# A change to a kernel

A Trainium2 kernel in raw Bass. Each change is traced through the code before it is run; then its result is given, and at the end why.

## The inputs

From the reference program:

~~~python
D_MODEL = 1024
BATCH = 1
SEQ = 128
DEPTH = 2
DEC_BATCH = 1
DEC_SEQ = 128
PAST_LEN = 128
F32 = jnp.float32
GRID_W = 64
HEAD_DIM = 64
HEADS_PER_GROUP = D_MODEL // (4 * HEAD_DIM)
MIX_WIDTH = 4 * HEADS_PER_GROUP * HEAD_DIM
WIN_HEADS = HEADS_PER_GROUP
WIN_KV_HEADS = WIN_HEADS // 2
WINDOW = 128
BLOCK = 128
DIFF_HEADS = HEADS_PER_GROUP
DIFF_HALF = HEAD_DIM // 2
MLA_HEADS = HEADS_PER_GROUP
MLA_Q_RANK = 3 * D_MODEL // 16
MLA_KV_RANK = D_MODEL // 8
MLA_NOPE = HEAD_DIM
MLA_ROPE = HEAD_DIM // 2
MLA_VDIM = HEAD_DIM
NA_HEADS = HEADS_PER_GROUP
NA_ROWS = 8
NA_COLS = 16
D_FF = ((8 * D_MODEL // 3 + 127) // 128) * 128
N_EXPERTS = 8
TOP_K = 2
D_FF_EXPERT = 7 * D_MODEL // 2
ROPE_THETA = 10000.0
EPS = 1e-6
NEG_INF = -1e30
DENSE_KEY_LIMIT = 2048
Q_BLOCK = 128
IN_WIDTH = sum(IN_SIZES)
kernel_name = 'hybrid_diffusion_parallel_heads_step'
~~~

The reference program's inputs, by name, type and shape:

~~~text
x_prompt: float32 [1, 128, 1024]
x_sample: float32 [1, 128, 1024]
cache_win_k: float32 [1, 2, 2, 128, 64]
cache_win_v: float32 [1, 2, 2, 128, 64]
cache_diff_k: float32 [1, 2, 4, 128, 64]
cache_diff_v: float32 [1, 2, 4, 128, 64]
cache_mla_ckv: float32 [1, 2, 128, 128]
cache_mla_kpe: float32 [1, 2, 128, 32]
cache_na_k: float32 [1, 2, 4, 128, 64]
cache_na_v: float32 [1, 2, 4, 128, 64]
c: float32 [1, 1024]
c_ctx: float32 [1024]
w_ada: float32 [2, 1024, 6144]
b_ada: float32 [2, 6144]
norm_mix_pre: float32 [2, 1024]
norm_mix_post: float32 [2, 1024]
norm_ffn_pre: float32 [2, 1024]
norm_ffn_post: float32 [2, 1024]
w_in: float32 [2, 1024, 2400]
w_o: float32 [2, 1024, 1024]
win_sink: float32 [2, 4]
diff_lq1: float32 [2, 32]
diff_lk1: float32 [2, 32]
diff_lq2: float32 [2, 32]
diff_lk2: float32 [2, 32]
diff_subln: float32 [2, 64]
mla_q_norm: float32 [2, 192]
mla_kv_norm: float32 [2, 128]
mla_wuq: float32 [2, 192, 384]
mla_wukv: float32 [2, 128, 512]
na_rpb: float32 [2, 4, 15, 31]
ffn_w_gate: float32 [1, 1024, 2816]
ffn_w_up: float32 [1, 1024, 2816]
ffn_w_down: float32 [1, 2816, 1024]
moe_router: float32 [1, 1024, 8]
moe_w_gate: float32 [1, 8, 1024, 3584]
moe_w_up: float32 [1, 8, 1024, 3584]
moe_w_down: float32 [1, 8, 3584, 1024]
~~~

## The kernel

This version passes the check below. Parts that the changes do not touch are left out, as marked.

~~~python
import math
from contextlib import ExitStack
import numpy as np
import concourse.bass as bass
from concourse import mybir
F32 = mybir.dt.float32
F32R = mybir.dt.float32r
I32 = mybir.dt.int32
ALU = mybir.AluOpType
ACT = mybir.ActivationFunctionType
AX = mybir.AxisListType.X
P = 128
D = 1024
# ... lines 14 to 22 left out
NE = 8
# ... lines 24 to 32 left out
CAP = P
QA, KA, VA, QB, KB, VB, CQ, CKV, KPE, QD, KD, VD = 0, 256, 384, 512, 768, 1024, 1280, 1472, 1600, 1632, 1888, 2144
C_ID, C_UP, C_ONE, C_IOTA, C_ANTI, C_MASK = 0, 128, 256, 384, 512, 640
# ... lines 36 to 67 left out
        for half, pos in ((0, i // GRID_W), (1, i % GRID_W)):
# ... lines 69 to 78 left out
def stream():
    units = []
    ffn = [("ffn", 0, n) for n in range(3 * NFF)]
    def ada(l, *ns):
        return [("ada", l, n) for n in ns]
    for l in range(DEPTH):
        win = [("win", l, n) for n in range(2 * NWIN)]
        wo = [("wo", l, n) for n in range(4)]
        if l == 0:
# ... lines 88 to 99 stand in the diff
SPLIT = [u for u in STREAM if u[0] != "ada"]
AT = {u: r for r, u in enumerate(STREAM)}
FFN_U = SPLIT.index(("ffn", 0, 0))
# ... lines 103 to 109 stand in the diff
    if c < 9:
# ... lines 111 to 129 left out
def wo_u(l, j):
    return SPLIT.index(("wo", l, 0)) + 2 * j
# ... lines 132 to 139 left out
def program(nc, ins, outs):
# ... lines 141 to 144 left out
    with ExitStack() as ctx:
# ... lines 146 to 164 left out
        x_hi = sb("x_hi", [P, 2, D], F32R)
        probs_all = nc.alloc_sbuf_tensor_at("probs", [P, 2, 2, 4, 256], F32, offset=x_hi_at)
        x_lo = sb("x_lo", [P, 2, D], F32R)
# ... lines 168 to 185 left out
        pos = sb("pos", [P, 2, 2, NE + 1])
        comb = sb("comb", [P, 2, NE + 1])
        flag = sb("flag", [P, 1], I32)
# ... lines 189 to 209 left out
        acc = [region[:, 6144 + D * s:6144 + D * (s + 1)] for s in range(2)]
# ... lines 211 to 226 left out
        ps = ctx.enter_context(nc.psum_tensor("ps", [P, 8, 512], F32))
# ... lines 228 to 240 left out
        ada_used, row_evac, mod_ready = sem("ada_unit_used"), sem("row_evac"), sem("mod_ready")
        win_mm0, y_mm0 = sem("win_s0_done"), sem("y_s0_done")
        nsq, nrs, nxn, nT, nhi, nlo = (sem(n) for n in ("norm_sq", "norm_rstd", "norm_rows", "norm_T", "norm_hi", "norm_lo"))
# ... lines 244 to 256 left out
        psq, prs, gb, gbs, x_upd = (sem(n) for n in ("post_sq", "post_rstd", "gate_bcast", "gate_bcast_sbuf", "x_updated"))
        f_sil, f_h, f_T, f_hi, f_lo = (sem(n) for n in ("ffn_silu", "ffn_h", "ffn_hT", "ffn_h_hi", "ffn_h_lo"))
        r_mm, r_rowT, r_row, r_diff, r_exp, r_pos, r_ready = (sem(n) for n in ("rt_logits", "rt_rows", "rt_rows_evac", "rt_diff", "rt_exp", "rt_pos", "rt_ready"))
        m_pick, m_gath, m_xhi, m_xlo, m_pw, m_bT, m_back = (sem(n) for n in ("moe_pick", "moe_gather", "moe_x_hi", "moe_x_lo", "moe_pick_w", "moe_back_T", "moe_back"))
        m_sil, m_h, m_T, m_hi, m_lo = (sem(n) for n in ("moe_silu", "moe_h", "moe_hT", "moe_h_hi", "moe_h_lo"))
# ... lines 262 to 343 left out
        def _(sp):
            def slot_free(r):
# ... lines 346 to 348 left out
                if before is None:
                    sp.wait_ge(lo_done, r - NRAW - MOE_R + MOE_U + 1)
                elif before[0] == "ada":
                    sp.wait_ge(ada_used, ada_end(*before[1:]))
                else:
                    sp.wait_ge(lo_done, SPLIT.index(before) + 1)
# ... lines 355 to 434 left out
            sp.wait_ge(r_ready, 1)
# ... lines 436 to 445 left out
        def _(pool):
            steps = [0]
            def link(i):
                steps[0] += 1
                i.then_inc(pool_step, 1)
                pool.wait_ge(pool_step, steps[0])
# ... lines 452 to 467 left out
            def post_half(l, s):
                o = 24 + 3 * (4 * l + s)
                pool.wait_ge(psq, sq_count(l, 0, s, 0))
                link(pool.tensor_scalar(stat[:, 120 + o // 3:121 + o // 3], stat[:, o:o + 1], D * EPS, None, ALU.add))
# ... lines 472 to 517 left out
            for l in range(DEPTH):
# ... lines 519 to 525 left out
                for s in range(2):
# ... lines 527 to 530 left out
                    link(pool.tensor_scalar(stat[:, o + 3:o + 4], stat[:, o + 1:o + 2], 1.0 / P, EPS, ALU.mult, ALU.add))
# ... lines 532 to 538 left out
                    rstd(stat[:, o + 8:o + 12], stat[:, o:o + 4], HD * EPS, drs)
# ... lines 540 to 545 stand in the diff
                    post_rstd(l, 0, s)
# ... lines 547 to 553 left out
            def rows_of_experts():
                pool.wait_ge(m_h, 1)
                for i in range(3):
                    pool.dma_start(y_dram[P * i:P * i + P, :], acc[i % 2]).then_inc(m_rows, 16)
                for s in range(2):
                    pool.wait_ge(r_row, s + 1)
                    pool.dma_start(h_dram[P * s:P * s + P, :], hrow[s]).then_inc(m_hrow, 16)
                pool.wait_ge(m_idx, 1)
                pool.wait_ge(m_hrow, 32)
# ... lines 563 to 569 stand in the diff
                            pool.wait_ge(m_rows, 48 + 16 * (e - 2))
                        pool.wait_ge(m_y0, e - 1)
                        pool.indirect_dma_start(y_dram, bass.IndirectOffsetOnAxis(ap=to_row[:, e - 2:e - 1], axis=0), y_row, None,
                                                compute_op=ALU.add).then_inc(m_rows, 16)
                pool.wait_ge(m_rows, 48 + 16 * (NE - 2))
                pool.wait_ge(m_y0, NE - 1)
                pool.indirect_dma_start(y_dram, bass.IndirectOffsetOnAxis(ap=to_row[:, NE - 2:NE - 1], axis=0), y_row, None,
                                        compute_op=ALU.add).then_inc(m_rows, 16)
                pool.wait_ge(m_rows, 48 + 16 * (NE - 1))
                for s in range(2):
                    pool.dma_start(acc[s], y_dram[P * s:P * s + P, :]).then_inc(m_sum, 16)
# ... lines 581 to 584 left out
        def _(act):
            split = [0]
            def hi(t, c):
# ... lines 588 to 592 left out
                act.activation(split_hi(c, slice(0, width(c))), raw[:, r % NRAW, 0:width(c)], ACT.Copy).then_inc(hi_done, 1)
            def split_to(end):
                for u in range(split[0], end):
                    hi(0, u)
                split[0] = max(split[0], end)
            steps = [0]
            def link(i):
                steps[0] += 1
                i.then_inc(act_step, 1)
                act.wait_ge(act_step, steps[0])
            act.wait_ge(in_c, 32)
            act.activation(rows_s, rows_c, ACT.Silu).then_inc(cond_silu, 1)
            def rows(l, k):
                m = SECTIONS.index((l, k))
                if m >= 2:
                    act.wait_ge(col_T, m - 1)
                act.wait_ge(ada_used, ada_end(l, 4 * k + 3))
                act.activation(mrow[:, m % 2, :], row_ps(m), ACT.Copy).then_inc(row_evac, 1)
# ... lines 611 to 623 left out
            def norm_h(l, which, s):
# ... lines 625 to 627 left out
                act.wait_ge(mod_ready, SECTIONS.index((l, 3 * which + (0 if which == 0 else 1))) + 1)
# ... lines 629 to 634 left out
            def norm_hi(l, which, s):
                q = 4 * l + 2 * which + s
                for h in range(2):
                    act.wait_ge(nh[h], q + 1)
                    act.activation(x_hi[:, s, 512 * h:512 * h + 512], h_of(l, which)[s][:, 512 * h:512 * h + 512],
                                   ACT.Copy).then_inc(nhi, 1)
# ... lines 641 to 665 left out
            def post_half(l, s, j):
                q = 4 * l + s
                n = sq_count(l, 0, s, j)
                y_done(l, 0, s, j)
                if n > 1:
                    act.wait_ge(psq, n - 1)
                act.activation(junk[:, 0:512], ps[:, 2 + 2 * s + j, :], ACT.Square,
                               accum_out=stat[:, 24 + 3 * q + j:25 + 3 * q + j]).then_inc(psq, 1)
# ... lines 674 to 682 left out
            def gate_rows(l, which, s, n, b):
                act.wait_ge(gb, 2 * (4 * l + 2 * which + s) + n + 1)
                act.activation(xn[:, s, 512 * n:512 * n + 512], ps[:, b, :], ACT.Copy).then_inc(gbs, 1)
            def ffn():
# ... lines 687 to 689 left out
                def h_round(f):
                    act.wait_ge(f_T, f + 1)
                    act.activation(h_hi[:, :], ps[:, 0, :], ACT.Copy).then_inc(f_hi, 1)
# ... lines 693 to 702 left out
                for f in range(NFF - 1):
                    block(0, FFN_U + 2 + 3 * f, f, begun=f == 0)
                    if f == 7:
                        rows(1, 1)
                split[0] = FFN_U + 2 + 3 * (NFF - 1)
                split_to(FFN_U + 3 * NFF)
                split_to(win_u(1, 0) + 1)
                rows(1, 0)
                h_round(NFF - 1)
                split_to(win_u(1, 0) + 2)
            def route():
                for s in range(2):
# ... lines 715 to 729 stand in the diff
                    act.wait_ge(used, gu_end)
                    act.activation(sil, ps[:, 6, :], ACT.Silu).then_inc(m_sil, 1)
                def h_round(n):
                    act.wait_ge(m_T, n + 1)
                    act.activation(h_hi[:, :], ps[:, 0, :], ACT.Copy).then_inc(m_hi, 1)
# ... lines 735 to 747 left out
                def back_copy(e):
# ... lines 749 to 752 left out
                    act.activation(back[:, :, :], ps[:, 1, 0:256].rearrange("p (s c) -> p s c", s=2), ACT.Copy).then_inc(m_back, 1)
                def expert(e, first, last=False):
# ... lines 755 to 782 left out
                    h_round(n0 + (NJ - 1))
# ... lines 784 to 789 stand in the diff
                if not p:
                    expert(NE - 1, False, last=True)
                y_round(NE - 1, last=True)
            for l in range(DEPTH):
# ... lines 794 to 823 left out
                for j in range(NWIN):
# ... lines 825 to 828 left out
                    for dst, src in proj_copies(0, j):
                        last = act.activation(dst, src, ACT.Copy)
                    last.then_inc(win_evac[0], 1)
                    if j == NWIN - 2:
                        c_sq(0)
                        act.activation(kp4[0].rearrange("p (h d) -> p h d", h=4),
                                       proj[0][:, KPE:KPE + 32].unsqueeze(1).to_broadcast([P, 4, 32]), ACT.Copy).then_inc(kp4_ready[0], 1)
                    split_to(min(win_u(l, j) + 4, win_u(l, NWIN)))
                for k in range(len(FIRST[0])):
# ... lines 838 to 845 stand in the diff
                    if i in (0, 2, 4, 6):
# ... lines 847 to 859 stand in the diff
                split_to(wo_u(l, 0) + 4)
                for n in range(2):
                    gate_rows(l, 0, 1, n, n)
                post_half(l, 1, 0)
                act.wait_ge(out_ctx[l], NOUT)
# ... lines 865 to 888 stand in the diff
            n = act.value_load(flag[0:1, 0:1], min_val=0, max_val=2 * P)
            with act.If(n > CAP):
# ... lines 891 to 895 left out
        def _(dve):
            steps, split = [0], [0]
            def link(i):
                steps[0] += 1
                i.then_inc(dve_step, 1)
                dve.wait_ge(dve_step, steps[0])
# ... lines 902 to 907 left out
            def split_to(end):
                for u in range(split[0], end):
                    lo(0, u)
                split[0] = max(split[0], end)
# ... lines 912 to 924 left out
            def section(l, k):
                sections[0] += 1
                assert SECTIONS[sections[0] - 1] == (l, k)
                dve.wait_ge(col_T, sections[0])
                src = col_ps(l, k).rearrange("p (t i s) -> p i t s", i=2, s=2)
                def col(v):
                    return v.rearrange("p (i t) -> p i t", i=2).unsqueeze(3).to_broadcast([P, 2, 4, 2])
                def two(v):
                    return v.rearrange("p (i t) s -> p i t s", i=2)
                if k % 3 == 0:
                    dve.tensor_tensor(two(mod[:, l, k, :, :]), src, col(bcol[:, l, k, :]), ALU.add).then_inc(mod_ready, 1)
                else:
                    link(dve.tensor_tensor(two(mtmp[:, :, :]), src, col(bcol[:, l, k, :]), ALU.add))
                    g = gcol[:, {1: 0, 2: 1, 4: 2, 5: 3}[k], l, :]
                    dve.scalar_tensor_tensor(out=mod[:, l, k, :, :], in0=mtmp[:, :, :], scalar=1.0 if k % 3 == 1 else 0.0,
                                             in1=b2(g, 2), op0=ALU.add, op1=ALU.mult).then_inc(mod_ready, 1)
                dve.wait_ge(mod_ready, sections[0])
# ... lines 942 to 950 left out
            def norm_lo(l, which, s):
                q = 4 * l + 2 * which + s
                for h in range(2):
                    n = slice(512 * h, 512 * h + 512)
                    dve.wait_ge(nhi, 2 * q + h + 1)
                    dve.tensor_sub(x_lo[:, s, n], h_of(l, which)[s][:, n], x_hi[:, s, n]).then_inc(nlo, 1)
# ... lines 957 to 970 left out
            def prep(l, k):
# ... lines 972 to 975 left out
                if step == "BM":
                    mask = cst[:, C_MASK:C_MASK + P].unsqueeze(1).to_broadcast([P, 4, P])
                    dve.tensor_tensor(bm.rearrange("p (h k) -> p h k", h=4), ps[:, b, :].rearrange("p (h k) -> p h k", h=4),
                                      mask, ALU.add).then_inc(prep_evac[1], 1)
# ... lines 980 to 998 left out
            def soft_pre(l, i):
# ... lines 1000 to 1003 left out
                mx, nb = sm[:, s, 0:4], sm[:, s, 4:8]
                if it == "D" and s == 1:
# ... lines 1006 to 1011 left out
                    dve.tensor_scalar(nb, mx, -1.0, None, ALU.mult).then_inc(sm_bias, 1)
                    return
                link(dve.tensor_reduce(mx, v, AX, ALU.max))
                if it != "A":
                    dve.tensor_scalar(nb, mx, -sc, None, ALU.mult).then_inc(sm_bias, 1)
# ... lines 1017 to 1019 left out
                dve.tensor_scalar(nb, sm[:, s, 24:28], -1.0, None, ALU.mult).then_inc(sm_bias, 1)
# ... lines 1021 to 1047 left out
            def soft_out(l, i):
# ... lines 1049 to 1051 left out
                if it not in ("B0", "B1"):
                    xo = xn[:, s, O_COL[it]:O_COL[it] + 256]
                    if it == "A":
                        dve.tensor_tensor(xo.rearrange("p (h d) -> p h d", h=4), out_view(s).rearrange("p (h d) -> p h d", h=4),
                                          b2(sm[:, s, 20:24], HD), ALU.mult).then_inc(o_evac, 1)
                    else:
                        dve.tensor_tensor(xo.rearrange("p (b a d) -> p a b d", b=2, a=2), out_view(s).rearrange("p (a b d) -> p a b d", a=2, b=2),
                                          sm[:, s, 20:24].rearrange("p (a b) -> p a b", a=2).unsqueeze(3).to_broadcast([P, 2, 2, HD]),
                                          ALU.mult).then_inc(o_evac, 1)
# ... lines 1061 to 1063 left out
                dve.tensor_tensor(ob, o, b2(sm[:, s, 20:24:2], HD), ALU.mult).then_inc(o_evac, 1)
                dve.wait_ge(o_evac, n)
                if it == "B1":
# ... lines 1067 to 1069 left out
                    dve.tensor_reduce(stat[:, st:st + 4], otmp[:, :].rearrange("p (h d) -> p h d", h=4), AX,
                                      ALU.add).then_inc(dsq, 1)
            def gated(l, which, s, j=None):
                q = 4 * l + 2 * which + s
                dve.wait_ge(psq, sq_count(l, which, s, j))
                dve.wait_ge(gbs, 2 * q + 2)
# ... lines 1076 to 1081 left out
            def residual(l, which, s):
                q = 4 * l + 2 * which + s
                dve.wait_ge(prs, q + 1)
                dve.scalar_tensor_tensor(out=x[:, s, :], in0=xn[:, s, :], scalar=stat[:, 26 + 3 * q:27 + 3 * q], in1=x[:, s, :],
                                         op0=ALU.mult, op1=ALU.add).then_inc(x_upd, 1)
# ... lines 1087 to 1112 left out
            def route():
                R = [rt[:, i, :].rearrange("p (s e) -> p s e", s=2) for i in range(8)]
                col = [rt[:, 11, 2 * i:2 * i + 2] for i in range(8)]
                logit, eq, sel1, sel2, rest, mask, wt, tmp = R
                m1, t, m2, dm, ex, g1, g2, mx = col
                rev = cst[:, C_REV8:C_REV8 + 8].unsqueeze(1).to_broadcast([P, 2, NE])
                def first_max(sel, v, m):
                    link(dve.tensor_reduce(m, v, AX, ALU.max))
                    link(dve.tensor_tensor(eq, v, b2(m, NE), ALU.is_equal))
                    link(dve.tensor_tensor(eq, eq, rev, ALU.mult))
                    link(dve.tensor_reduce(t, eq, AX, ALU.max))
                    link(dve.tensor_tensor(sel, eq, b2(t, NE), ALU.is_equal))
                dve.wait_ge(r_mm, 1)
                link(dve.tensor_copy(logit, ps[:, 2, 0:16].rearrange("p (s e) -> p s e", s=2)))
# ... lines 1127 to 1154 stand in the diff
                    dve.tensor_scalar(pick[:, s, :], iota, pos[:, 1, s, bass.ds(e, 1)], None, ALU.is_equal)
                    last = dve.tensor_scalar(pickw[:, s, :], iota, pos[:, 1, s, bass.ds(e, 1)], comb[:, s, bass.ds(e, 1)],
                                             ALU.is_equal, ALU.mult)
                last.then_inc(m_pick, 1)
            def picks_of(first, end):
                for e in range(first, end):
                    for s in range(2):
                        last = dve.tensor_scalar(pick_all[:, e, s, :], cst[:, C_IOTA:C_IOTA + P], pos[:, 0, s, e:e + 1], None, ALU.is_equal)
                return last
            def slot_tables():
# ... lines 1165 to 1168 left out
                dve.tensor_scalar(from_row[:, :], val[:, :, 1], 1.0, 0.0, ALU.subtract, ALU.max)
# ... lines 1170 to 1178 stand in the diff
                    dve.wait_ge(m_sil, n + 2)
                    dve.wait_ge(used, up_end)
                    dve.tensor_mul(hid, ps[:, 7, :], sil).then_inc(m_h, 1)
# ... lines 1182 to 1184 left out
                def y_rest(e):
                    dve.wait_ge(m_y0, e + (8 * p + 1))
                    dve.scalar_tensor_tensor(out=y_lo[:, :].rearrange("p (a b) -> p a b", a=2), in0=ps[:, 2:4, :],
                                             scalar=gate if p else gates_e[:, e:e + 1],
                                             in1=y_hi[:, :].rearrange("p (a b) -> p a b", a=2), op0=ALU.mult,
                                             op1=ALU.subtract).then_inc(m_y1, 1)
# ... lines 1191 to 1197 left out
                def expert(e, first, last=False):
# ... lines 1199 to 1207 left out
                    if first and not p:
                        dve.tensor_copy(slot_in[:, :, :, 0], comb[:, :, 0:NE])
                        dve.tensor_copy(slot_in[:, :, :, 1], cst[:, C_TOK:C_TOK + 2].unsqueeze(2).to_broadcast([P, 2, NE]))
                        picks_of(1, NE).then_inc(m_pick, 1)
                    lo(7 * e, b + 6)
                    if p:
# ... lines 1214 to 1220 stand in the diff
                    h_rest(n0)
# ... lines 1222 to 1234 left out
                    if not last:
# ... lines 1236 to 1244 stand in the diff
                if not p:
# ... lines 1246 to 1248 left out
            for l in range(DEPTH):
                lam_init = 0.8 - 0.6 * math.exp(-0.3 * l)
                if l == 0:
# ... lines 1252 to 1260 left out
                    for s in range(2):
                        dve.tensor_tensor(h[s][:, 0:4, :], h[s][:, 0:4, :], b2(mod[:, 0, 0, 0:4, s], P), ALU.add).then_inc(nh[0], 1)
# ... lines 1263 to 1314 left out
                link(dve.tensor_scalar(par[:, R_SUB:R_SUB + 64], par[:, R_SUB:R_SUB + 64], (1.0 - lam_init) * math.sqrt(HD), None, ALU.mult))
                soft_pre(l, 0)
                soft_pre(l, 1)
                for i in range(10):
# ... lines 1319 to 1321 left out
                    if i + 2 < 10:
# ... lines 1323 to 1330 stand in the diff
                        n = 2 * l + s
# ... lines 1332 to 1334 left out
                        link(dve.tensor_tensor(o4, o4, b2(stat[:, st:st + 4], HD), ALU.mult))
                        dve.tensor_tensor(o4, o4, par[:, R_SUB:R_SUB + 64].unsqueeze(1).to_broadcast([P, 4, HD]),
                                          ALU.mult).then_inc(o_ready, 1)
                    if i >= 6:
                        split_to(wo_u(l, 0) + {6: 1, 7: 1, 8: 2, 9: 3}[i])
                for s in range(2):
# ... lines 1341 to 1346 stand in the diff
                split_to(wo_u(l, 2) + 2 - l)
# ... lines 1348 to 1366 stand in the diff
            n = dve.value_load(flag[0:1, 0:1], min_val=0, max_val=2 * P)
            with dve.If(n > CAP):
# ... lines 1369 to 1372 left out
            for s in range(2):
                residual(1, 1, s)
        @block.tensor
        def _(pe):
# ... lines 1377 to 1408 left out
            def ada(l, n):
                r, h, m = AT["ada", l, n], n % 2, SECTIONS.index((l, n // 4))
                if n % 4 == 0:
                    same = [i for i in range(m) if row_bank(i) == row_bank(m)]
                    if same:
                        pe.wait_ge(row_evac, same[-1] + 1)
                        if row_bank(m) == 1:
                            pe.wait_ge(mod_ready, same[-1] + 1)
                pe.wait_ge(raw_in[r % NRAW], 16 * (r // NRAW + 1))
                for kt in range(4):
                    last = pe.matmul(row_ps(m)[CG * kt:CG * kt + CG, :], cond[:, 4 * h + kt, n // 2 % 2, :],
                                     raw[:, r % NRAW, 512 * kt:512 * kt + 512], start=n % 4 == 0, stop=n % 4 == 3)
                last.then_inc(ada_used, 1)
            def columns(l, k):
                m = SECTIONS.index((l, k))
                pe.wait_ge(row_evac, m + 1)
                if m:
                    pe.wait_ge(mod_ready, m)
                for kt in range(4):
                    last = pe.matmul(col_ps(l, k)[:, 4 * kt:4 * kt + 4], mrow[:, m % 2, P * kt:P * kt + P],
                                     cst[:, C_SEL:C_SEL + 4], start=True, stop=True)
                last.then_inc(col_T, 1)
            def cols(k, n):
                return slice(n * k, n * k + n)
            def norm_T(l, which, s):
                q = 4 * l + 2 * which + s
                if q >= 2:
                    pe.wait_ge(gbs, 2 * (q - q % 2))
                for k in range(KT):
                    if k % 4 == 0:
                        pe.wait_ge(nxn, 2 * q + k // 4 + 1)
                    last = pe.transpose(ps[:, T_bank(l, which, s) + k // 4, cols(k % 4, P)], xn[:, s, cols(k, P)], ident())
                    if k % 4 == 3:
                        last.then_inc(nT, 1)
# ... lines 1443 to 1446 left out
            def gates(l, which, s, n, b):
                k = 3 * which + 2
                pe.wait_ge(mod_ready, SECTIONS.index((l, k)) + 1)
                for i in range(4):
                    last = pe.matmul(ps[:, b, cols(i, P)], mod[:, l, k, 4 * n + i, s:s + 1].to_broadcast([P, P]), ident(),
                                     start=True, stop=True)
                last.then_inc(gb, 1)
# ... lines 1454 to 1524 left out
            def item_scores(l, i):
# ... lines 1526 to 1532 left out
                def rows(n):
                    return slice(64 * (n // 2), 64 * (n // 2) + 64) if s else slice(0, P)
                for group in ((0, 2), (1, 3)) if s else ((0,), (1,), (2,), (3,)):
# ... lines 1536 to 1540 left out
                    if it == "C":
                        k = nk * KEYS["rope"]
                        for n in group:
                            last = pe.matmul(v[:, n, :], qz[rows(n), QZ["rope"], s, n, :], keys[s][rows(n), k:k + nk], start=False, stop=True)
                last.then_inc(scores, 1)
            def item_T(l, i):
# ... lines 1547 to 1550 left out
                else:
# ... lines 1552 to 1559 stand in the diff
                last.then_inc(pT, 1)
            def item_out(l, i):
# ... lines 1562 to 1581 left out
                                         start=kb == 0, stop=kb == s)
# ... lines 1583 to 1590 stand in the diff
                some(9)
# ... lines 1592 to 1603 left out
                for i in range(10):
                    item_T(l, i)
                    if i + 2 < 10:
# ... lines 1607 to 1615 stand in the diff
                pe.wait_ge(o_evac, 10 * l + 9 + s)
                for k in range(KT):
                    last = pe.transpose(o_T(s)[:, k // 4, cols(k % 4, P)], xn[:, s, cols(k, P)], ident())
# ... lines 1619 to 1624 stand in the diff
                            pe.wait_ge(o_hi, 2 * l + s + 1)
                            pe.wait_ge(o_lo, 2 * l + s + 1)
                        for h in range(2):
                            last = products_of(s, wo_u(l, j) + h, [(ps[:, 2 + 2 * s + j, :], *xcols(s, 4 * h + k), cols(k, 512),
                                                                    h == 0 and k == 0, h == 1 and k == 3) for k in range(4)])
                            if j == s == h == 0:
# ... lines 1631 to 1644 stand in the diff
                                    for s in range(2) for k in range(KT)])
# ... lines 1646 to 1658 left out
                def block(c, f):
# ... lines 1660 to 1664 left out
                    if 1 <= f <= 4:
                        pe.wait_ge(gbs, f + 3)
# ... lines 1667 to 1676 left out
                for s in range(2):
                    if s:
                        pe.wait_ge(row_evac, SECTIONS.index((0, 5)) + 1)
# ... lines 1680 to 1699 left out
            def route():
# ... lines 1701 to 1710 stand in the diff
                        last = pe.matmul(ps[:, 2, cols(s, NE)], hT[s][:, cols(k, P)], rtr[:, k, :], start=k == 0, stop=k == KT - 1)
                    if s:
                        last.then_inc(r_mm, 1)
# ... lines 1714 to 1722 stand in the diff
                for n, pair in enumerate(((up, None), (one, up), (one, one))):
                    for s, m in enumerate(pair):
# ... lines 1725 to 1730 stand in the diff
                    pe.wait_ge(m_pick, n + 3 if p else 1)
                    for k in range(KT):
# ... lines 1733 to 1744 stand in the diff
                        pe.transpose(ps[:, 1, cols(t, P)], pick_all[:, NE - 1, t, :], ident())
# ... lines 1746 to 1749 left out
                def slot_T():
                    for t in range(2):
                        pe.transpose(ps[:, 1, cols(t, P)], pick[:, t, :], ident())
# ... lines 1753 to 1760 stand in the diff
                    pe.wait_ge(m_h, n + 2)
# ... lines 1762 to 1772 left out
                def combine(e):
# ... lines 1774 to 1776 left out
                    for s in range(2):
                        for h in range(2):
                            pe.matmul(ps[:, 4 - 2 * s + h, :], back[:, s, :], y_hi[:, cols(h, 512)], start=True, stop=False)
                            last = pe.matmul(ps[:, 4 - 2 * s + h, :], back[:, s, :], y_lo[:, cols(h, 512)], start=False, stop=True)
# ... lines 1781 to 1790 stand in the diff
                        if not first:
# ... lines 1792 to 1794 left out
                    gate_up(7 * e, b + 4, 0)
                    hidden_T(n0)
                    gate_up(7 * e + 1, b, 1)
# ... lines 1798 to 1804 left out
                    with pe.Fori(2, NJ) as j:
# ... lines 1806 to 1808 left out
                        gate_up(7 * e + j, b, 1)
# ... lines 1810 to 1814 left out
                        gathered_T(e + 1)
# ... lines 1816 to 1825 stand in the diff
                if not p:
                    expert(NE - 1, False, last=True)
                combine(NE - 1)
            for l in range(DEPTH):
                if l == 0:
                    pe.wait_ge(cond_ready, 1)
                    for n in (4, 5, 6, 7):
                        ada(0, n)
# ... lines 1834 to 1869 left out
            pe.wait_ge(r_ready, 1)
# ... lines 1871 to 1894 left out
~~~

## The check

Each version is built for the chip and then run in the instruction-level simulator with its race detector on. The run must end, and the outputs must be finite and agree with the reference within bounds. A version can fail by a data race, a semaphore race, a deadlock, NaN or inf, wrong values, a read of memory that it has not written, or a refusal by the build. The simulator fills memory that was never written with NaN and refuses most reads of bytes that still belong to an earlier tile. The race detector takes semaphore waits and drains, with what follows from them, as order. Queue order serves between TensorE's matmuls and transposes, except in the row-tile case below; on another engine it does not order a compute instruction's write after an earlier compute instruction's read, whatever the distance. It also counts as data races, when nothing orders them, two engines on one PSUM bank and 32-partition quadrant, reads included; two matmuls from different row tiles of one tiling mode into one bank and quadrant; and two Pool instructions in which different Q7 cores both read or both write the same 16 partitions, the cores being counted from each operand's start partition. A wait on an engine's compute instruction covers its earlier compute instructions. Most reads of SBUF or PSUM bytes last written under another tensor's name are refused, padding included.

## Change 1, to the kernel above

~~~diff
--- before.py
+++ after.py
@@ -88,12 +88,12 @@
             units += ada(0, 4, 5, 6, 7, 0, 1, 2, 3) + win + ada(0, 8, 9, 10, 11)
         else:
             units += win[:2] + ada(1, 8, 9, 10, 11) + win[2:]
-        units += ada(l, 12, 13, 14, 15, 16, 17) + wo[:1] + ada(l, 18) + wo[1:2] + ada(l, 19, 20, 21) + wo[2:]
-        if l == 0:
+        if l:
+            units += ada(1, 12, 13, 14, 15) + wo[:2] + ada(1, 16) + wo[2:3] + ada(1, 17) + wo[3:] + ada(1, 18, 19, 20, 21, 22, 23)
+        else:
+            units += ada(0, 12, 13, 14, 15, 16, 17) + wo[:1] + ada(0, 18) + wo[1:2] + ada(0, 19, 20, 21) + wo[2:]
             units += ffn[:2] + ada(0, 22, 23) + ffn[2:23] + ada(1, 4, 5) + ffn[23:26] + ada(1, 6, 7) + ffn[26:29]
             units += ada(1, 0, 1) + ffn[29:31] + ada(1, 2, 3) + ffn[31:]
-        else:
-            units += ada(1, 22, 23)
     return units
 STREAM = stream()
 ADA = [u for u in STREAM if u[0] == "ada"]
@@ -103,7 +103,10 @@
 MOE_R, MOE_U = len(STREAM), len(SPLIT)
 SECTIONS = [(l, k) for l in range(DEPTH) for k in (1, 0, 2, 3, 4, 5)]
 ROW_BANK = {(0, 1): 7, (0, 0): 6, (1, 1): 1, (1, 0): 1}
-COL_BANK = {(0, 1): 7, (0, 0): 6, (1, 5): 3}
+COL_BANK = {(0, 1): 7, (0, 0): 6, (0, 4): 6, (1, 4): 6, (1, 5): 7}
+ITEM_ADA = [{0: 12, 1: 13, 2: 14, 3: 15, 4: 16, 5: 17, 8: 18, 9: 19}, {8: 16, 9: 17}]
+OUT_ADA = [(20, 21), (18, 19)]
+ITEM_COLS = [{2: (0, 2), 6: (0, 3)}, {0: (1, 2), 2: (1, 3)}]
 def row_bank(m):
     return ROW_BANK.get(SECTIONS[m], 7)
 def slot(c):
@@ -540,6 +543,10 @@
                 if l:
                     pool.wait_ge(o_evac, 20)
                     pool.dma_start(rtr, router[0].rearrange("(k p) e -> p k e", p=P)).then_inc(in_rtr, 16)
+                    for s in range(2):
+                        pool.memset(acc[s], 0.0)
+                    pool.memset(comb[:, :, :], 0.0)
+                    pool.memset(pos[:, :, :, :], -1.0 - 2 * P).then_inc(m_h, 1)
                 for s in range(2):
                     post_half(l, s)
                 for s in range(2):
@@ -563,7 +570,7 @@
                 pool.wait_ge(m_rows, 48)
                 for e in range(NE):
                     if e:
-                        pool.wait_ge(m_gath, e)
+                        pool.wait_ge(m_gath, 2 * e)
                         pool.indirect_dma_start(g_row, None, h_dram, bass.IndirectOffsetOnAxis(ap=from_row[:, e:e + 1], axis=0)).then_inc(m_grow, 16)
                     if e > 1:
                         if e > 2:
@@ -715,15 +722,17 @@
                     act.wait_ge(r_rowT, s + 1)
                     act.activation(hrow[s].rearrange("p (a b) -> p a b", a=2), ps[:, 4 * s:4 * s + 2, :], ACT.Copy).then_inc(r_row, 1)
                     if s == 0:
-                        split_to(MOE_U + 3)
-                    for n in range(2):
-                        gate_rows(1, 1, s, n, 6 + n)
+                        split_to(MOE_U + 2)
                 act.wait_ge(r_diff, 1)
                 act.activation(rt[:, 11, 8:10], rt[:, 11, 6:8], ACT.Exp).then_inc(r_exp, 1)
                 act.activation(rt[:, 9, 0:1], rt[:, 11, 6:7], ACT.Copy).then_inc(m_sil, 1)
+                for s in range(2):
+                    for n in range(2):
+                        gate_rows(1, 1, s, n, 6 - 6 * s + n)
             def gathered_hi(n):
-                act.wait_ge(m_gath, n + 1)
-                act.activation(x_hi[:, 0, :].rearrange("p (a b) -> p a b", a=2), ps[:, 4:6, :], ACT.Copy).then_inc(m_xhi, 1)
+                for h in range(2):
+                    act.wait_ge(m_gath, 2 * n + (h + 1))
+                    act.activation(x_hi[:, 0, 512 * h:512 * h + 512], ps[:, 4 + h, :], ACT.Copy).then_inc(m_xhi, 1)
             def moe(p):
                 b = MOE_U + 42 * NE * p
                 def silu(gu_end):
@@ -784,6 +793,8 @@
                     if not last:
                         gathered_hi(e + (8 * p + 1))
                 gathered_hi(8 * p)
+                if p == 0:
+                    split_to(MOE_U + 3)
                 expert(0, True)
                 with act.Fori(1, NE if p else NE - 1) as e:
                     expert(e, False)
@@ -838,8 +849,7 @@
                     prep(l, k)
                 act.wait_ge(lam_s, l + 1)
                 act.activation(lam[:, 2:4], lam[:, 0:2], ACT.Exp).then_inc(lam_e, 1)
-                if l == 0:
-                    rows(0, 2)
+                rows(l, 2 + l)
                 for i in range(2):
                     exps(l, i)
                 for i in range(10):
@@ -847,13 +857,17 @@
                         prep(l, len(FIRST[0]) + i // 2)
                     if i + 2 < 10:
                         exps(l, i + 2)
-                    if i in (3, 7):
-                        rows(l, 3 + i // 4)
+                    if l == 0 and i == 3:
+                        rows(0, 3)
                     if i >= 6:
                         split_to(wo_u(l, 0) + {6: 1, 7: 1, 8: 2, 9: 3}[i])
+                if l == 0:
+                    rows(0, 4)
                 for s in range(2):
                     act.wait_ge(oT, 2 * l + s + 1)
                     act.activation(x_hi[:, s, :].rearrange("p (a b) -> p a b", a=2), o_T(s), ACT.Copy).then_inc(o_hi, 1)
+                    if l and s == 0:
+                        rows(1, 4)
                 for n in range(2):
                     gate_rows(l, 0, 0, n, n)
                 post_half(l, 0, 0)
@@ -865,24 +879,22 @@
                 split_to(wo_u(l, 2) + 2 - l)
                 post_half(l, 0, 1)
                 norm_sq(l, 1, 0)
+                if l:
+                    post_half(l, 1, 1)
                 norm_scale(l, 1, 0)
-                post_half(l, 1, 1)
+                if l == 0:
+                    post_half(l, 1, 1)
                 norm_h(l, 1, 0)
                 if l == 0:
                     norm_hi(l, 1, 0)
-                else:
-                    rows(l, 5)
-                    split_to(wo_u(l, 2) + 2)
                 norm_sq(l, 1, 1)
                 norm_scale(l, 1, 1)
-                if l == 0:
-                    rows(l, 5)
+                rows(l, 5)
                 norm_h(l, 1, 1)
                 if l == 0:
                     norm_hi(l, 1, 1)
                     split_to(FFN_U + 3)
                     ffn()
-            split_to(MOE_U + 2)
             route()
             moe(0)
             act.wait_ge(r_ready, 1)
@@ -1127,28 +1139,29 @@
                 first_max(sel1, logit, m1)
                 link(dve.scalar_tensor_tensor(out=rest, in0=sel1, scalar=-3.0e38, in1=logit, op0=ALU.mult, op1=ALU.add))
                 first_max(sel2, rest, m2)
-                link(dve.tensor_add(mask, sel1, sel2))
-                dve.tensor_sub(dm, m2, m1).then_inc(r_diff, 1)
+                dve.tensor_sub(dm, m2, m1)
+                dve.tensor_add(mask, sel1, sel2).then_inc(r_diff, 1)
+                dve.wait_ge(m_h, 1)
+                dve.wait_ge(r_pos, 1)
                 for s in range(2):
-                    last = dve.memset(acc[s], 0.0)
-                last.then_inc(m_h, 1)
+                    last = dve.scalar_tensor_tensor(out=tmp[:, s, :], in0=ps[:, 3, 8 * s:8 * s + 8], scalar=1.0,
+                                                    in1=mask[:, s, :], op0=ALU.add, op1=ALU.mult)
+                link(last)
+                link(dve.tensor_scalar(pos[:, 0, :, 0:NE], tmp, 1.0, None, ALU.subtract))
+                picks_of(0, 1).then_inc(m_pick, 1)
+                dve.tensor_scalar(pos[:, 1, :, 0:NE], tmp, 1.0 + CAP, None, ALU.subtract)
+                link(dve.tensor_reduce(mx[:, 0:1], ps[:, 3, 16:24], AX, ALU.max))
+                dve.tensor_copy(flag[:, :], mx[:, 0:1]).then_inc(r_ready, 1)
+                split_to(MOE_U + 2)
+                gathered_lo(0)
                 dve.wait_ge(r_exp, 1)
                 link(dve.tensor_scalar(tmp[:, 0, 0:2], ex, 1.0, None, ALU.add))
                 link(dve.reciprocal(g1, tmp[:, 0, 0:2]))
                 link(dve.tensor_mul(g2, ex, g1))
                 link(dve.tensor_tensor(wt, sel1, b2(g1, NE), ALU.mult))
                 link(dve.tensor_tensor(tmp, sel2, b2(g2, NE), ALU.mult))
-                link(dve.memset(comb[:, :, :], 0.0))
-                link(dve.memset(pos[:, :, :, :], -1.0 - 2 * P))
                 link(dve.tensor_add(comb[:, :, 0:NE], wt, tmp))
-                dve.wait_ge(r_pos, 1)
-                for s in range(2):
-                    link(dve.scalar_tensor_tensor(out=tmp[:, s, :], in0=ps[:, 3, 8 * s:8 * s + 8], scalar=1.0,
-                                                  in1=mask[:, s, :], op0=ALU.add, op1=ALU.mult))
-                for p in range(2):
-                    link(dve.tensor_scalar(pos[:, p, :, 0:NE], tmp, 1.0 + CAP * p, None, ALU.subtract))
-                link(dve.tensor_reduce(mx[:, 0:1], ps[:, 3, 16:24], AX, ALU.max))
-                dve.tensor_copy(flag[:, :], mx[:, 0:1]).then_inc(r_ready, 1)
+                split_to(MOE_U + 3)
             def picks(e):
                 iota = cst[:, C_IOTA:C_IOTA + P]
                 for s in range(2):
@@ -1170,9 +1183,10 @@
                 link(dve.tensor_scalar(t, val[:, :, 1], 0.0, cst[:, C_DUM:C_DUM + 1], ALU.is_equal, ALU.mult))
                 dve.scalar_tensor_tensor(out=to_row[:, :], in0=val[:, :, 1], scalar=-1.0, in1=t, op0=ALU.add, op1=ALU.add).then_inc(m_idx, 1)
             def gathered_lo(n):
-                dve.wait_ge(m_xhi, n + 1)
-                dve.tensor_sub(x_lo[:, 0, :].rearrange("p (a b) -> p a b", a=2), ps[:, 4:6, :],
-                               x_hi[:, 0, :].rearrange("p (a b) -> p a b", a=2)).then_inc(m_xlo, 1)
+                for h in range(2):
+                    dve.wait_ge(m_xhi, 2 * n + (h + 1))
+                    dve.tensor_sub(x_lo[:, 0, 512 * h:512 * h + 512], ps[:, 4 + h, :],
+                                   x_hi[:, 0, 512 * h:512 * h + 512]).then_inc(m_xlo, 1)
             def moe(p):
                 b = MOE_U + 42 * NE * p
                 def hidden(n, up_end):
@@ -1214,7 +1228,7 @@
                         if not first:
                             accumulate(e - 1)
                         dve.wait_ge(m_bT, e + 2)
-                        dve.wait_ge(m_gath, e + 9)
+                        dve.wait_ge(m_gath, 2 * e + 18)
                         picks(e + 1)
                     lo(7 * e, b + 7)
                     lo(7 * e, b + 8)
@@ -1236,9 +1250,7 @@
                         gathered_lo(e + (8 * p + 1))
                 if p:
                     picks(0)
-                else:
-                    picks_of(0, 1).then_inc(m_pick, 1)
-                gathered_lo(8 * p)
+                    gathered_lo(8)
                 expert(0, True)
                 with dve.Fori(1, NE if p else NE - 1) as e:
                     expert(e, False)
@@ -1323,8 +1335,8 @@
                         soft_pre(l, i + 2)
                     if i in (1, 3, 5, 7):
                         prep(l, len(FIRST[1]) + i // 2)
-                    if i in (2, 4, 8):
-                        section(l, {2: 2, 4: 3, 8: 4}[i])
+                    if i in ITEM_COLS[l]:
+                        section(*ITEM_COLS[l][i])
                     soft_out(l, i)
                     if i in (6, 7):
                         s = i - 6
@@ -1341,6 +1353,7 @@
                     dve.wait_ge(o_hi, 2 * l + s + 1)
                     dve.tensor_sub(x_lo[:, s, :].rearrange("p (a b) -> p a b", a=2), o_T(s),
                                    x_hi[:, s, :].rearrange("p (a b) -> p a b", a=2)).then_inc(o_lo, 1)
+                section(l, 4)
                 gated(l, 0, 0, 0)
                 split_to(wo_u(l, 0) + 4)
                 gated(l, 0, 1, 0)
@@ -1348,19 +1361,20 @@
                 gated(l, 0, 0, 1)
                 residual(l, 0, 0)
                 gated(l, 0, 1, 1)
+                if l:
+                    residual(l, 0, 1)
                 dve.wait_ge(out_ctx[l], NOUT)
                 norm_h(l, 1, 0)
-                residual(l, 0, 1)
                 if l == 0:
+                    residual(l, 0, 1)
                     norm_lo(l, 1, 0)
-                split_to(wo_u(l, 2) + 2)
+                    split_to(wo_u(l, 2) + 2)
                 norm_h(l, 1, 1)
                 if l == 0:
                     norm_lo(l, 1, 1)
                     split_to(FFN_U + 3)
                     ffn()
             section(1, 5)
-            split_to(MOE_U + 3)
             route()
             moe(0)
             dve.wait_ge(r_ready, 1)
@@ -1552,8 +1566,8 @@
                     pe.wait_ge(probs_ready, n + 1)
                 if n:
                     pe.wait_ge(pt_evac, n)
-                if i in (3, 5, 9):
-                    pe.wait_ge(mod_ready, SECTIONS.index((l, {3: 2, 5: 3, 9: 4}[i])) + 1)
+                if i - 1 in ITEM_COLS[l]:
+                    pe.wait_ge(mod_ready, SECTIONS.index(ITEM_COLS[l][i - 1]) + 1)
                 for kb in range(1 + i % 2):
                     for h in range(2 if pairs else 4):
                         last = pe.transpose(ps[:, kb, cols(h, P)], probs(i)[:, 2 * h if pairs else h, cols(kb, P)], ident())
@@ -1583,8 +1597,7 @@
                 last.then_inc(o_mm, 1)
             def attention(l):
                 def some(n):
-                    if l == 0:
-                        ada(0, n)
+                    ada(l, n + 4 * l)
                 some(8)
                 for k in range(3):
                     prep(l, 0, k)
@@ -1607,9 +1620,10 @@
                         item_scores(l, i + 2)
                     if i < 8:
                         prep(l, i % 2, len(FIRST[i % 2]) + i // 2)
-                    ada(l, 12 + i)
-                    if i in (2, 4, 8):
-                        columns(l, {2: 2, 4: 3, 8: 4}[i])
+                    if i in ITEM_ADA[l]:
+                        ada(l, ITEM_ADA[l][i])
+                    if i in ITEM_COLS[l]:
+                        columns(*ITEM_COLS[l][i])
                     item_out(l, i)
             def out_T(l, s):
                 pe.wait_ge(o_ready, 2 * l + s + 1)
@@ -1619,6 +1633,8 @@
                 last.then_inc(oT, 1)
             def out_projection(l):
                 out_T(l, 0)
+                for n in OUT_ADA[l]:
+                    ada(l, n)
                 for j in range(2):
                     for s in range(2):
                         if j == 0:
@@ -1631,14 +1647,18 @@
                                 out_T(l, 1)
                         if s == 0:
                             last.then_inc(y_mm0, 1)
+                        if j == s == 0:
+                            columns(l, 4)
                         if j == 0:
                             if s:
                                 pe.wait_ge(gbs, 2 * (4 * l + 1))
                             for n in range(2):
                                 gates(l, 0, s, n, n)
-                ada(l, 22)
+                ada(l, 22 - 2 * l)
                 norm_T(l, 1, 0)
-                ada(l, 23)
+                ada(l, 23 - 2 * l)
+                if l:
+                    ada(1, 22)
             def dense():
                 def gate_up(t, c, up):
                     products(t, c, [(ps[:, 6 + s, 256 * up:256 * up + 256], *xcols(s, k), cols(k, 256), k == 0, k == KT - 1)
@@ -1701,10 +1721,9 @@
                 pe.wait_ge(in_rtr, 16)
                 for s in range(2):
                     if s:
+                        ada(1, 23)
+                        norm_T(1, 1, 1)
                         columns(1, 5)
-                        norm_T(1, 1, 1)
-                        for n in range(2):
-                            gates(1, 1, 0, n, 6 + n)
                     for h in range(2):
                         pe.wait_ge(nh[h], 6 + s + 1)
                     for k in range(KT):
@@ -1714,9 +1733,8 @@
                     for k in range(KT):
                         last = pe.transpose(ps[:, 4 * s + k // 4, cols(k % 4, P)], hT[s][:, cols(k, P)], ident())
                     last.then_inc(r_rowT, 1)
-                pe.wait_ge(gbs, 14)
                 for n in range(2):
-                    gates(1, 1, 1, n, 6 + n)
+                    gates(1, 1, 0, n, 6 + n)
                 pe.wait_ge(r_diff, 1)
                 up, one = cst[:, C_UP:C_UP + P], cst[:, C_ONE:C_ONE + P]
                 mask = [rt[:, 5, cols(s, NE)] for s in range(2)]
@@ -1725,6 +1743,8 @@
                         if m is not None:
                             last = pe.matmul(ps[:, 3, cols(n, NE)], m, mask[s], start=s == 0, stop=s == 1 or pair[1] is None)
                 last.then_inc(r_pos, 1)
+                for n in range(2):
+                    gates(1, 1, 1, n, n)
             def moe(p):
                 b = MOE_U + 42 * NE * p
                 def gather(n):
@@ -1733,12 +1753,14 @@
                         for s in range(2):
                             last = pe.matmul(ps[:, 4 + k // 4, cols(k % 4, P)], hrow[s][:, cols(k, P)], pick[:, s, :] if p else pick_all[:, 0, s, :],
                                              start=s == 0, stop=s == 1)
-                    last.then_inc(m_gath, 1)
+                        if k % 4 == 3:
+                            last.then_inc(m_gath, 1)
                 def gathered_T(n):
                     pe.wait_ge(m_grow, 16 * n)
                     for k in range(KT):
                         last = pe.transpose(ps[:, 4 + k // 4, cols(k % 4, P)], g_row[:, cols(k, P)], ident())
-                    last.then_inc(m_gath, 1)
+                        if k % 4 == 3:
+                            last.then_inc(m_gath, 1)
                 def slots():
                     pe.wait_ge(m_pick, 2)
                     for t in range(2):
@@ -1753,8 +1775,11 @@
                     for t in range(2):
                         last = pe.matmul(ps[:, 1, 256:257], pickw[:, t, :], cst[:, C_ONE:C_ONE + 1], start=t == 0, stop=t == 1)
                     last.then_inc(m_bT, 1)
-                def gate_up(t, c, up):
+                def gate_up(t, c, up, x=None):
                     for h in range(2):
+                        if x is not None:
+                            pe.wait_ge(m_xhi, 2 * x + (h + 1))
+                            pe.wait_ge(m_xlo, 2 * x + (h + 1))
                         products(t, c + h, [(ps[:, 6 + up, :], *xcols(0, 4 * h + k), cols(k, 512), h == 0 and k == 0, h == 1 and k == 3)
                                             for k in range(4)])
                 def hidden_T(n):
@@ -1781,10 +1806,8 @@
                         last.then_inc(m_c, 1)
                 def expert(e, first, last=False):
                     n0 = 7 * e + 56 * p
-                    pe.wait_ge(m_xhi, e + (8 * p + 1))
-                    pe.wait_ge(m_xlo, e + (8 * p + 1))
                     pe.wait_ge(m_sil, n0 + 1)
-                    gate_up(7 * e, b, 0)
+                    gate_up(7 * e, b, 0, e + 8 * p)
                     pe.wait_ge(m_h, n0 + 1)
                     gate_up(7 * e, b + 2, 1)
                     if p:
@@ -1816,10 +1839,11 @@
                     down(7 * e, b + 40, n0 + (NJ - 1), final=True)
                 if p == 0:
                     pe.wait_ge(r_row, 2)
-                    pe.wait_ge(gbs, 16)
                 else:
                     pe.wait_ge(m_acc, 2)
                 gather(0)
+                if p == 0:
+                    pe.wait_ge(gbs, 16)
                 expert(0, True)
                 with pe.Fori(1, NE if p else NE - 1) as e:
                     expert(e, False)
~~~

### Trace

**Step 1. Hunks in diff order.**
- `stream()`: layer 1 raw order becomes ada 12-15, wo0, wo1, ada16, wo2, ada17, wo3, ada18-23.
- Tables: COL_BANK puts (0,4) and (1,4) in bank 6 and (1,5) in bank 7; ITEM_ADA, OUT_ADA and ITEM_COLS are new.
- Pool: memsets of acc, comb and pos, incrementing m_h.
- Pool experts: waits m_gath 2e.
- ACT route: splits only to MOE_U+2; all gate_rows go after r_diff, in banks 6,7 for s=0 and 0,1 for s=1. gathered_hi goes in halves.
- ACT moe: split to MOE_U+3 after gathered_hi.
- ACT attention: rows(1,3), rows(0,4), rows(1,4) and rows(1,5) move; post_half and splits move.
- DVE route: memsets removed, positions before weights, picks_of(0,1) and gathered_lo(0) inside.
- DVE gathered_lo in halves; the pass 1 wait is m_gath 2e+18; moe(0) drops its picks.
- DVE attention: sections by ITEM_COLS, section(l,4) in the projection, residual and splits reordered.
- PE item_T, some, items, out_projection: the matching moves of ada and columns.
- PE route: ada(1,23), norm_T, columns(1,5); gates(1,1,0) to 6,7 after the loop, with `pe.wait_ge(gbs, 14)` gone; gates(1,1,1) to 0,1 after r_pos.
- PE gather, gathered_T and gate_up: half counts; the gbs 16 wait moves after gather(0).

**Step 2. Does the section order still hold?** DVE runs (0,2) at item 2, (0,3) at item 6 and (0,4) in the projection. For layer 1 it runs (1,2) at item 0, (1,3) at item 2, then (1,4) and (1,5). That matches SECTIONS. rows(0,3) at i=3 needs ada 15, issued by PE at i=3. ada(0,16) at i=4 waits row_evac 4, which rows(0,3) supplies. rows(1,3) has m=9 and waits col_T 8, met by columns(1,0). rows(1,4) has m=10 and waits col_T 9, met at item 0. No cycle appears.

**Step 3. Do the item columns collide with transposes?** The default column bank is in a left-out line. item_T writes bank 1 only for odd i, and columns fall at items 0, 2 and 6. The next item waits through `if i - 1 in ITEM_COLS[l]`: item 1 of layer 1 waits mod_ready 9, and item 3 waits 10. If the bank is 1, this closes it. columns(l,4) in bank 6 comes after out_T(l,1), which waits o_evac 10l+10, so the last item output has left PSUM by then.

**Step 4. Can raw loading deadlock?** In layer 1, rows(1,4) needs ada19. Its load needs the unit NRAW places before it freed. The preceding units are ada18, wo3, ada17, wo2. With NRAW 4 the needed unit is wo2, split at i=9; with NRAW 3 it is ada17, used at item 9. Only NRAW 2 would need wo3, whose DVE split stands after section(1,4). NRAW is left out; no deadlock is shown. In layer 0, wo2 for i=9 needs wo1 (NRAW 4) or ada19 (NRAW 3), both reached.

**Step 5. m_h with two incrementing engines.** Pool makes the first increment on the pos memset. DVE executes `dve.wait_ge(m_h, 1)` before any of its own increments in hidden, so counts 2 and up follow it. Pool's acc and comb memsets precede the pos memset and are covered by that wait. Where acc overlays attention buffers is left out.

**Step 6. Half counts.** gather(0) gives m_gath 1 and 2, each gathered_T two more. Pool waits 2e: for e=1 that is 2, for e=7 it is 14. Pass 0 ends at 16, and gather(0) of pass 1 gives 18. picks(e+1) waits 2e+18, which is 18 at e=0. gate_up waits m_xhi 1 then 2 for x=0, and 17 then 18 for x=8. These agree.

**Step 7. DVE route.** dm is written just before mask, and r_diff sits on mask; a wait on a later instruction covers dm. ACT reads `rt[:, 11, 6:8]`, which is dm. tmp is linked before pos, and pos before picks. gathered_lo(0) waits m_xhi 1 and 2. ACT reaches gathered_hi after gate_rows, PE supplies gb 13-16 without waiting on that DVE step, and gather needs m_pick 1, already given. No cycle.

**Step 8. gates(1,1,0) in banks 6 and 7.** Bank 7 holds columns (1,5), written after row_evac 12. gates waits `mod_ready` 12, so DVE has read the columns. Bank 6 was last read by section(1,4), also covered. This closes.

**Step 9. gates(1,1,1) in banks 0 and 1: who used them last?** For s=0, PE writes `pe.transpose(ps[:, 4 * s + k // 4, ...])`, banks 0 and 1, and increments r_rowT to 1. ACT reads them by `act.activation(hrow[s]..., ps[:, 4 * s:4 * s + 2, :], ACT.Copy).then_inc(r_row, 1)`. The new `gates(1, 1, 1, n, n)` writes ps[:, 0] and ps[:, 1]. Is there a wait that carries ACT's r_row 1 to PE?

PE's waits after the s=0 transposes, in order:
- ada(1,23): raw_in, a load from SP.
- norm_T(1,1,1): gbs 12 and nxn, both from before route on ACT.
- columns(1,5): row_evac 12, from rows(1,5), before route on ACT; mod_ready 11, DVE.
- nh[h] 8: both halves come from norm_h(1,1,1), before route.
- gates(1,1,0): mod_ready 12, from section(1,5), which waits col_T 12.
- r_diff 1: DVE, after `dve.wait_ge(r_mm, 1)` and links only.
- gates(1,1,1): mod_ready 12 again.

None follows ACT's hrow copy of s=0. The raw load of ada 23 was freed by units used before route. DVE's path to r_diff takes nothing from route on ACT; its wait for split data comes after r_pos.

**Step 10. Does a later wait rescue it?** `pe.wait_ge(r_row, 2)` is in moe(0), after gates(1,1,1) has been issued. The wait for gbs 16 is later still. The removed `pe.wait_ge(gbs, 14)` followed ACT's gate_rows for s=0, which in ACT's order stood behind the first hrow copy. The former gates also used banks 6 and 7, so banks 0 and 1 never relied on it. The printed lines from in_rtr to the end of route are continuous, and gates is printed whole. The write and the read are unordered. They share both bank and bytes, all four quadrants. The Trainium skill's page "PSUM — Partial Sum Buffer" says that TensorE writing while ScalarE reads one bank and quadrant is a collision, to be guarded by a semaphore. The long DVE chain before r_diff makes overlap unlikely in time, but it is no order.

**Step 11. Remaining places.** gather(0) writes banks 4 and 5 after r_row 2, so the second hrow copy is covered. DVE reads bank 3 after r_pos while PE goes to 0 and 1, which are different banks. The later uses of bank 0 by hidden work and of bank 1 by slots follow gbs 16.

**Step 12. Weighing.** Space does not grow, and the counts and cycles close as far as printed. The missing order of step 9 holds on every schedule: PE's gate matmuls for s=1 have no wait behind ACT's read of banks 0 and 1. The expected first failure is a data race in PSUM in route, reported against ACT's hrow copy. The left-out overlays of acc and pick_all are a lesser, unproved risk.

Verdict before the run: it fails with a data race (chance of passing: 6 in 100).

### Result

The version failed with a data race.

~~~text
PsumBankConflict: PSUM bank conflict (core 0): PE WRITE(ps) and the earlier Activation READ(ps) both use PSUM bank 0, partitions 0-31, and nothing orders them: the earlier instruction is Activation instruction #356 and engine PE is only synchronized with Activation instructions through #355.
Prior Instruction I-1693 : ACT Activation wait:S[rt_rows]>=1 out=[dt.float32@region_set+2048:[[11904, 128], [1, 1024]]] in=[dt.float32@ps_set:[[4096, 128], [1, 1024]], 0, 1, 0] func=ActivationFunctionType.Copy  update:S[rt_rows_evac]++1
Current Instruction I-7737 :  PE Matmult wait:S[mod_ready]>=12 out=[dt.float32@ps_set:[[4096, 128], [1, 128]]] in=[dt.float32@cst_set:[[977, 128], [1, 128]], dt.float32@mod_set+177:[[192, 128], [0, 128]]] start_tensor_calc=True stop_tensor_calc=True tile_size=(128, 128) tile_position=(0, 0) 
~~~

## Trying a fix

Step 9 found this fault: the message's PE Matmult into PSUM bank 0 is the first of `gates(1, 1, 1, n, n)`, and Activation instruction #356 is the s=0 `hrow` copy, which increments `rt_rows_evac`. PE is covered only through #355. The repair must supply `r_row` 1 before those gates.

~~~diff
--- before.py
+++ after.py
@@ -1744,4 +1744,5 @@
                             last = pe.matmul(ps[:, 3, cols(n, NE)], m, mask[s], start=s == 0, stop=s == 1 or pair[1] is None)
                 last.then_inc(r_pos, 1)
+                pe.wait_ge(r_row, 1)
                 for n in range(2):
                     gates(1, 1, 1, n, n)
~~~

ACT increments `r_row` when its s=0 copy out of banks 0 and 1 completes, so the new wait orders both gate writes behind that read. ACT reaches the copy after `r_rowT` 1, which PE gave earlier, so no cycle arises. No count or space changes. The remaining risk is a fault the first one hid, in the left-out overlays under `acc` and `pick_all` or in the halved gathers. Chance of passing: 77 in 100.

The patched version passed the check.

The run confirms that `pe.wait_ge(r_row, 1)` is enough for the check; the patched version was not run on a chip. The patch cures the fault. It gives up only the overlap of `gates(1, 1, 1, n, n)` with ACT's s=0 copy, which was the race itself, and keeps every part of the change. The overlays under `acc` and `pick_all`, which the forecast named as left out, raised no error in the run.

## Why change 1 failed

A TensorE write needs a wait that follows the last read of the same PSUM bank and quadrant by another engine. The check states this rule, and the Trainium skill's page "PSUM — Partial Sum Buffer" agrees: on a chip an overlap raises `PSUM_COLLISION` with wrong data, and a late copy would read gate values into `hrow`. Timing may hide it. Before the change, the gates stayed in banks 6 and 7, away from this copy.

The trace in hindsight. The forecast was right. Step 9 decided it: it listed PE's waits and found none behind the s=0 copy. The recounted values hold: gbs 12 for q=7, row_evac 12, nh 8, mod_ready 12.

Step 8's "Bank 6 was last read by section(1,4)" rests on the left-out `T_bank`. Steps 3 and 4 lean on the left-out column bank and NRAW, and Step 12's overlay doubt on left-out buffers.

The patched version keeps the new banks, the section order, the m_h split and the half counts, and it passed, so none of those doubts failed the check.

To carry over. When a matmul group moves to other PSUM banks, find the last read or write by another engine in each new bank and quadrant, and a wait on the issuing engine that follows that access, directly or through other waits. A wait for the matmul's own operands, here mod_ready, need not cover it.
